# A change to a kernel

A Trainium2 kernel in Tile. Each change is traced through the code before it is run; then its result is given, and at the end why.

## The inputs

From the reference program:

~~~python
D_MODEL = 1024
BATCH = 1
SEQ = 256
DEPTH = 2
F32 = jnp.float32
CTX_LEN = 256
GRID_W = 64
N_EVEN = (DEPTH + 1) // 2
N_ODD = DEPTH // 2
N_MOD = 6
NORM_EPS = 1e-6
ML_HEADS = 4
ML_DH = 128
ML_W = ML_HEADS * ML_DH
ML_CHUNK = 64
AT_HEADS = 8
AT_KV = 2
AT_G = AT_HEADS // AT_KV
AT_DH = 64
AT_W = AT_HEADS * AT_DH
AT_KVW = AT_KV * AT_DH
Q_BLOCK = 128
ROPE_THETA = 10000.0
ROPE_NF = AT_DH // 4
EV_SPLITS = (ML_W, 2 * ML_W, 3 * ML_W, 4 * ML_W, 4 * ML_W + 4 * ML_HEADS,
             4 * ML_W + 4 * ML_HEADS + AT_W, 4 * ML_W + 4 * ML_HEADS + AT_W + AT_KVW)
EV_IN = 4 * ML_W + 4 * ML_HEADS + AT_W + 2 * AT_KVW
EV_MIX = ML_W + AT_W
S5_W = 512
S5_GSIZE = 16
S5_GROUPS = S5_W // S5_GSIZE
S5_N = 64
S5_CHUNK = 128
SSD_HEADS = 8
SSD_P = 64
SSD_W = SSD_HEADS * SSD_P
SSD_G = 2
SSD_N = 128
SSD_CONV = 3
SSD_CHUNK = 128
SSD_CONV_CH = SSD_W + 2 * SSD_G * SSD_N
OD_SPLITS = (S5_W, S5_W + SSD_W, S5_W + SSD_W + SSD_CONV_CH)
OD_MIX = S5_W + SSD_W
MOE_GROUPS = 4
~~~

The reference program's inputs, by name, type and shape:

~~~text
x: float32 [1, 256, 1024]
c: float32 [1, 1024]
ctx: float32 [1, 256, 1024]
c_ctx: float32 [1024]
ada_w: float32 [2, 1024, 6144]
ada_b: float32 [2, 6144]
norm_mix: float32 [2, 1024]
norm_ffn: float32 [2, 1024]
ev_w_in: float32 [1, 1024, 2832]
ev_w_out: float32 [1, 1024, 1024]
ml_gate_b: float32 [1, 16]
ml_norm: float32 [1, 512]
at_q_norm: float32 [1, 64]
at_k_norm: float32 [1, 64]
od_w_in: float32 [1, 1024, 2064]
od_w_out: float32 [1, 1024, 1024]
s5_a_re: float32 [1, 2, 32, 64]
s5_a_im: float32 [1, 2, 32, 64]
s5_log_dt: float32 [1, 2, 32]
s5_b_re: float32 [1, 2, 32, 64, 16]
s5_b_im: float32 [1, 2, 32, 64, 16]
s5_c_re: float32 [1, 2, 32, 16, 64]
s5_c_im: float32 [1, 2, 32, 16, 64]
s5_d: float32 [1, 512]
s5_glu_w: float32 [1, 512, 512]
s5_glu_b: float32 [1, 512]
ssd_conv_w: float32 [1, 3, 1024]
ssd_conv_b: float32 [1, 1024]
ssd_dt_bias: float32 [1, 2, 8]
ssd_a_log: float32 [1, 2, 8]
ssd_d: float32 [1, 8]
ssd_norm: float32 [1, 512]
moe_gr_w: float32 [2, 1024, 4]
moe_gr_b: float32 [2, 4]
moe_er_w: float32 [2, 1024, 16]
moe_er_b: float32 [2, 16]
moe_w_gate: float32 [2, 16, 1024, 512]
moe_w_up: float32 [2, 16, 1024, 512]
moe_w_down: float32 [2, 16, 512, 1024]
~~~

## The kernel

This version passes the check below. Parts that the changes do not touch are left out, as marked.

~~~python
import math
from itertools import chain, cycle
from contextlib import ExitStack, contextmanager
import concourse.bass as bass
import concourse.tile as tile
from concourse import mybir
from concourse._compat import with_exitstack
from concourse.bass import ds
F32 = mybir.dt.float32
F32R = mybir.dt.float32r
BF = mybir.dt.bfloat16
I32 = mybir.dt.int32
# ... lines 13 to 18 left out
D = 1024
KD = 8
T = 512
# ... lines 22 to 24 left out
class Net:
# ... lines 26 to 38 left out
    def phase(self, name, ps, **sb):
        with self.tc.tile_pool(name=name + "s", bufs=2, reuse_waits="tile") as self.sm, self.sub(name, **sb), \
                self.tc.tile_pool(name=name + "p", bufs=1, space=PSUM, reuse_waits="tile") as self.pp:
            self.npb = ps
            yield
# ... lines 44 to 46 left out
    def t(self, tag, shape, dt=F32):
        p, sb = next(x for x in reversed(self.pools) if tag in x[1])
        if isinstance(sb[tag], str):
            return self.t(sb[tag], shape, dt)
        if not isinstance(sb[tag], int):
            return self.t(next(sb[tag]), shape, dt)
        return p.tile(list(shape), dt, name=self.nm(tag), tag=tag, bufs=sb[tag])
    def skip(self, tag, n):
        for _ in range(n):
            self.t(tag, [128, 1])
    def ps(self, shape=(128, 512), tag="ps", dt=F32):
        if isinstance(self.npb[tag], str):
            tag = self.npb[tag]
        return self.pp.tile(list(shape), dt, name=self.nm("ps"), tag=tag, bufs=self.npb[tag])
    def split(self, hi, lo, src, eng=None):
# ... lines 62 to 83 left out
    def setup(self):
# ... lines 85 to 92 left out
        self.ident = c.tile([128, 128], F32, name="ident")
        nc.vector.tensor_scalar(self.ident, jp, 0.0, None, op0=ALU.is_equal)
# ... lines 95 to 103 left out
    def ada_part(self, l, v):
        nc = self.nc
        src = self.a["ada_w"][l].rearrange("(p k) f -> p k f", k=KD)
# ... lines 107 to 175 left out
        for _ in range(n):
# ... lines 177 to 179 left out
    def after(self, ins, *deps):
        for d in deps:
            self.tc.add_manual_dep(ins.ins, d.ins.name, mybir.DependencyInfo(mybir.DependencyClass.NoSync, mybir.DependencyReason.DATA),
                                   reason="slots")
# ... lines 184 to 210 left out
                p = self.ps(tag=("ps", "a", "b")[kp % 3])
# ... lines 212 to 227 left out
    def h1T(self, out, xT, sh, sc, chunked=False):
# ... lines 229 to 248 left out
class Even(Net):
# ... lines 250 to 274 left out
    def in_w(self, src, c0, c1, eng=None, lo="wl"):
        src, n = src.rearrange("(p k) f -> p k f", k=KD), c1 - c0
        return self.split_w([(lambda w, k=k: [(w, src[:, k:k + 4, c0:c1])]) for k in (0, 4)], n, ("wh", lo), eng)
    def split_w(self, loads, n, tags, eng=None, hold=()):
        hi, lo = (self.t(t, [128, KD, n], F32R) for t in tags)
        for h, f in enumerate(loads):
# ... lines 281 to 284 left out
            self.after(self.nc.scalar.copy(hi[:, k], w), *hold)
# ... lines 286 to 293 left out
    def attn_prep(self, ax, i, qT, kT, va):
        nc = self.nc
        ss = self.sm.tile([128, 10], F32, name=self.nm("qss"), tag="qss")
        for c0, h0, h1 in ((16, 0, 8), (528, 8, 10)):
            sq = self.t("s2", [128, 512])[:, :64 * (h1 - h0)]
# ... lines 299 to 304 left out
        qp = self.t("s2", [128, 512])
        kp = self.t("kp", [128, 128])
        for j, (c0, nh) in enumerate(((16, 8), (528, 2))):
            src = ax[:, c0:c0 + 64 * nh]
            dst = self.t("s2", [128, 512])[:, :64 * nh]
            sv, dv = (t.rearrange("p (h d) -> p h d", d=64) for t in (src, dst))
            if i < 2:
                nc.vector.tensor_mul(dv, sv, self.ag[:, j, None, :].to_broadcast([128, nh, 64]))
            else:
                t = self.t("s2", [128, 512])[:, :64 * nh]
                s4 = src.rearrange("p (h r s f) -> p h r s f", r=2, s=2, f=16)
# ... lines 316 to 321 left out
                nc.vector.tensor_add(dst, dst, t)
            if j:
                nc.vector.tensor_mul(kp.rearrange("p (h d) -> p h d", d=64), dv, rs[:, 8:10, None].to_broadcast([128, 2, 64]))
            else:
                nc.vector.tensor_mul(qp.rearrange("p (g v d) -> p v g d", v=2, g=4),
                                     dst.rearrange("p (v g d) -> p v g d", v=2, g=4),
                                     rs[:, 0:8].rearrange("p (v g) -> p v g", v=2)[:, :, :, None].to_broadcast([128, 2, 4, 64]))
        p = self.ps(tag="b")
        for g in range(4):
            nc.tensor.transpose(p[:, g * 128:(g + 1) * 128], qp[:, g * 128:(g + 1) * 128], self.ident)
        nc.scalar.copy(qT[:, :, i * 128:(i + 1) * 128], p.rearrange("p (g t) -> p g t", g=4))
        p = self.ps([128, 128], "b")
        nc.tensor.transpose(p, kp, self.ident)
        nc.scalar.copy(kT[:, i * 128:(i + 1) * 128], p)
        nc.gpsimd.tensor_copy(va[:, i, :], ax[:, 656:784])
    def attn(self, qT, kT, va, mixA):
        nc = self.nc
        for i in range(NT):
            nk = 2 if i < 2 else 4
            po = self.ps(tag="o")
            for g in range(4):
                pt = self.t("s4", [128, 2, 4, 128])
                for kv in range(2):
# ... lines 345 to 350 left out
                    pe = self.t("s2", [128, 512])
# ... lines 352 to 355 left out
                    for b in range(nk):
                        nc.tensor.transpose(p[:, b * 128:(b + 1) * 128], pe[:, b * 128:(b + 1) * 128], self.ident)
# ... lines 358 to 372 left out
    def ml_gates(self, gp):
        nc = self.nc
        p = self.ps(tag="b")
        for i in range(NT):
            nc.tensor.transpose(p[:, i * 128:(i + 1) * 128], gp[:, i, :], self.ident)
        f, lf, M = (self.t("s2", [36, T]) for i in range(3))
        am = self.t("s2", [128, T])
# ... lines 380 to 399 left out
        nM = [self.t("nM", [36, T], F32R) for _ in range(2)]
        self.split(nM[0], nM[1], M)
        p = self.ps(tag="b")
        for i in range(NT):
            nc.tensor.transpose(p[:, i * 128:(i + 1) * 128], am[:, i * 128:(i + 1) * 128], self.ident)
# ... lines 405 to 410 left out
    def mlstm(self, cols, nM, qT, kT, v1, hh):
# ... lines 412 to 414 left out
        for h in range(ML_H):
            W = []
# ... lines 417 to 438 left out
            for sb in range(4):
# ... lines 440 to 442 left out
                for d in range(2):
                    w, offs, _ = W[d]
                    for _, a, b in e_pieces(d, sb):
                        n, off = (b - a) * 128, offs[sb, a]
                        nc.vector.tensor_mul(w[:, off:off + n], w[:, off:off + n], s[:, a * 128 - t0:b * 128 - t0])
            for tb in range(4):
                pn = self.ps([128, 2, 129], "b")
                for d in range(2):
                    w, _, where = W[d]
# ... lines 452 to 460 left out
                t = self.t("s2", [128, 128])
# ... lines 462 to 464 left out
        def fin(mixM):
# ... lines 466 to 469 left out
            for tb in range(4):
                p = self.ps(tag="b")
                for h in range(ML_H):
                    nc.vector.tensor_scalar(hh[:, tb, h, :], hh[:, tb, h, :], r[:, tb, h:h + 1], None, op0=ALU.mult)
                    nc.tensor.transpose(p[:, h * 128:(h + 1) * 128], hh[:, tb, h, :], self.ident)
# ... lines 475 to 477 left out
    def even(self, hT, bg):
        nc, src = self.nc, self.a["ev_w_in"][0]
# ... lines 480 to 482 left out
        gp = self.t("s2", [128, NT, 128])
        nc.gpsimd.memset(gp, 0.0)
        ax = [self.t("s4", [128, 784]) for _ in range(NT)]
        for j, (c0, c1) in enumerate(((0, 262), (262, 524), (524, 784))):
            w = self.in_w(src, 2048 + c0, 2048 + c1)
# ... lines 488 to 494 left out
            self.bg(next(bg))
# ... lines 496 to 500 left out
        mixA = [self.t("mA", [128, 4, T], F32R) for _ in range(2)]
# ... lines 502 to 504 left out
        for i in range(NT):
            self.after(nc.gpsimd.dma_start(self.yd[i * 256:(i + 1) * 256].rearrange("(p n) (m f) -> p (n m) f", p=128, f=256),
# ... lines 507 to 509 left out
        for j, dst in enumerate((qT, kT)):
            for hp in range(2):
                w = self.in_w(src, 512 * j + 256 * hp, 512 * j + 256 * hp + 256)
                for h in range(2 * hp, 2 * hp + 2):
                    p = self.ps()
                    self.tra(p, hT, w, (h % 2) * 128)
                    if j:
                        nc.vector.tensor_scalar(dst[:, h, :], p, 128 ** -0.5, None, op0=ALU.mult)
                    else:
                        nc.scalar.copy(dst[:, h, :], p)
                self.bg(next(bg))
        v1 = self.t("m8", [128, NT, ML_H, 130])
        nc.gpsimd.memset(v1[:, :, :, 128:130], 1.0)
        for c in range(2):
            w = self.in_w(src, 1024 + 256 * c, 1280 + 256 * c)
# ... lines 525 to 528 left out
            self.bg(next(bg))
        hh = self.t("m8", [128, NT, ML_H, 128])
        fin = self.mlstm(cols, nM, qT, kT, v1, hh)
        for c in range(2):
            w = self.in_w(src, 1536 + 256 * c, 1792 + 256 * c)
# ... lines 534 to 540 left out
            self.bg(next(bg))
        mixM = [self.t("hT", [128, 4, T], F32R) for _ in range(2)]
# ... lines 543 to 545 left out
    def out_proj0(self, mix):
        wo = self.a["ev_w_out"][0]
        for ins in self.load_x():
            self.after(ins, self.lastW, self.lastP)
# ... lines 550 to 561 left out
    def out_proj(self, mm, l, tiles, hold):
# ... lines 563 to 568 left out
        for j, i in enumerate(tiles):
            r = 0 if i < 2 else 1
            ss = self.sm.tile([128, 4], F32, name=self.nm("ss"), tag="ss")
            for c4 in range(4):
                c = slice(c4 * 256, c4 * 256 + 256)
                p = self.ps([128, 256], ("ps", "a")[c4 % 2])
                self.lastM = mm(p, i, c4)
                with self.tc.high_priority():
                    t = self.t("s2", [128, 256])
# ... lines 578 to 584 left out
    def layer0(self):
        with self.phase("E", dict(ps=2, a=2, b=2, o=1, d=1), wh=2, wl=2), self.sub("Eh", hT=4), \
                self.sub("E1", s2=6, s4=4, scr=1), self.sub("Em", m8=4), self.sub("Ea", mA=2), \
# ... lines 588 to 590 left out
            for _ in range(8):
                next(first)
            self.load_x()
            for _ in range(8):
                next(first)
            xT = [self.t("m8", [128, 4, T]) for _ in range(2)]
            self.xnT(xT)
            next(first, None)
            self.bgw = chain(self.ada_b(0), self.ada_a(1), self.ada_b(1))
            mix = self.even(self.h1T(self.h1_tiles(), xT, *self.shsc[0]), EVEN_BG)
            self.out_proj0(mix)
EVEN_BG = (4, 4, 6, 6, 6, 6, 6, 6, 6, 6, 6)
def rope_table():
# ... lines 604 to 607 left out
    for r, pos in enumerate(((t // 64), (t % 64))):
        ang = pos.astype(np.float32)[:, None] * inv
        cs, sn = np.cos(ang.astype(np.float64)), np.sin(ang.astype(np.float64))
        b = 32 * r
        out[:, 0, b:b + 16] = cs
        out[:, 0, b + 16:b + 32] = cs
        out[:, 1, b:b + 16] = -sn
# ... lines 615 to 620 stand in the diff
        self.tri = c.tile([128, 128], BF, name="tri")
        nc.vector.tensor_scalar(self.tri, self.jp, 0.0, None, op0=ALU.is_gt)
        self.ones = c.tile([128, 128], BF, name="ones")
        nc.gpsimd.memset(self.ones, 1.0)
        self.slot = c.tile([128, 96], F32, name="slot")
        nc.gpsimd.iota(self.slot, pattern=[[1, 96]], base=1, channel_multiplier=0, allow_small_or_imprecise_dtypes=True)
# ... lines 627 to 644 left out
    def moe_prep(self, l, nt, conds, hold):
# ... lines 646 to 658 left out
        for c in conds[::-1]:
# ... lines 660 to 667 left out
            for v in (2, 1):
                self.after(nc.sync.dma_start(t[:, 2 - v, :], self.md[l][c:c + 1, v * D:(v + 1) * D].to_broadcast([128, D])), *hold)
            self.As[c] = t[:, 0, :], t[:, 1, :]
        self.lg = self.const.tile([128, nt, 20], F32, name=self.nm("lg"), tag="lg", bufs=1)
    def moe_norm(self, l, j, i, chunk, ss, last):
# ... lines 673 to 679 left out
        xT = self.t("s2", [128, 2, 128])
        for k in range(2):
            self.after(nc.tensor.transpose(q[:, k, :], x[:, chunk * 256 + k * 128:chunk * 256 + k * 128 + 128], self.ident), self.lastM)
        nc.vector.tensor_copy(xT, q)
        for k in range(2):
            kk = 2 * chunk + k
            nc.tensor.matmul(p, xT[:, k, :], self.rwA[c][:, kk, :], start=(kk == 0), stop=(kk == KD - 1))
# ... lines 687 to 710 left out
    def route(self, lg, nt):
# ... lines 712 to 742 left out
        pr_ = self.ps([128, nt + 1, 16], "tr")
# ... lines 744 to 769 left out
    def slots(self, nt, C, rnd, tag=""):
        nc, sm = self.nc, self.sm
        p = self.ps([C, 32], "tr")
# ... lines 773 to 791 left out
    def expert_w(self, l, e, eng=None):
        nc, a = self.nc, self.a
        eng, self.lastD = iter(eng or [nc.sync] * 6), []
        gu = [[self.t("w", [128, 4, 512]) for _ in range(2)] for _ in range(2)]
        wd = [self.t("w", [128, 2, D]) for _ in range(2)]
        for h in range(2):
            for t, nm in zip(gu, ("moe_w_gate", "moe_w_up")):
                self.lastD.append(next(eng).dma_start(t[h], a[nm][l, ds(e, 1)].rearrange("o (p h k) f -> p (o h) k f", h=2, k=4)[:, h]))
        for h in range(2):
            self.lastD.append(next(eng).dma_start(wd[h], a["moe_w_down"][l, ds(e, 1)].rearrange("o (h p k) f -> (o h) p k f", h=2, k=2)[h]))
        return (lambda k: gu[0][k // 4][:, k % 4, :], lambda k: gu[1][k // 4][:, k % 4, :], lambda h, k: wd[h][:, k, :])
    def gather(self, gi, C):
        nc = self.nc
        xg = self.t("xg", [C, D])
        self.lastG = nc.gpsimd.indirect_dma_start(out=xg, out_offset=None, in_=self.h2d[:, :],
                                                  in_offset=bass.IndirectOffsetOnAxis(ap=gi, axis=0))
        xv = xg.rearrange("q (d b) -> q b d", b=KD)
        xT = self.t("xT", [128, KD, C])
        for q in range(2):
            p = self.ps([128, 4, C], "x")
            for k in range(4):
                nc.tensor.transpose(p[:, k, :], xv[:, 4 * q + k, :], self.ident[:C, :C])
            if q:
                nc.scalar.copy(xT[:, 4:8, :], p)
            else:
                nc.vector.tensor_copy(xT[:, 0:4, :], p)
        return xT
    def expert_up(self, xT, ws, C, tag="s2"):
        nc = self.nc
        wg, wu, _ = ws
        P = self.ps(tag="gu")
        Q = self.ps([128, 256], "gu") if C > 64 else None
        for k in range(KD):
            for j in range(4):
                self.up = nc.tensor.matmul(P[32 * j:32 * j + 32, :], xT[:, k, 32 * (j % 2):32 * (j % 2) + 32], (wg, wu)[j // 2](k),
                                           start=(k == 0), stop=(k == KD - 1))
            for j in range(4 if C > 64 else 0):
                nc.tensor.matmul(Q[32 * j:32 * j + 32, :], xT[:, k, 64:96], (wg, wu)[j // 2](k)[:, (j % 2) * 256:(j % 2) * 256 + 256],
# ... lines 830 to 837 left out
    def expert_down(self, act, ws, si, C):
        nc, wd = self.nc, ws[2]
        tr = self.ps([128, 384], "tr")
        n1 = 384 if C > 64 else 256
        for n in range(4):
            h, kk = divmod(n, 2)
            nc.tensor.transpose(tr[:, n * 64:n * 64 + 64], act[0][:, h * 256 + kk:(h + 1) * 256:2], self.ident[0:64, 0:64])
        for kk in range(2 if C > 64 else 0):
            nc.tensor.transpose(tr[:, 256 + kk * 64:320 + kk * 64], act[1][:, kk::2], self.ident[0:64, 0:64])
        aT = self.t("aT", [128, 384])
        self.lastA = nc.vector.tensor_copy(aT[:, :n1], tr[:, :n1])
        O = self.ps(tag="o")
        O2 = self.ps([128, 256], "o") if C > 64 else None
        for n in range(4):
            h, kk = divmod(n, 2)
            for j in range(4):
                hf, b = divmod(j, 2)
                nc.tensor.matmul(O[32 * j:32 * j + 32, :], aT[:, n * 64 + 32 * b:n * 64 + 32 * b + 32], wd(h, kk)[:, hf * 512:hf * 512 + 512],
                                 start=(n == 0), stop=(n == 3))
            o = 256 + kk * 64 + 32 * h
            for c in range(4 if C > 64 else 0):
                nc.tensor.matmul(O2[32 * c:32 * c + 32, :], aT[:, o:o + 32], wd(h, kk)[:, c * 256:c * 256 + 256],
                                 start=(n == 0), stop=(n == 3))
        y = self.t("y2", [128, 512])
        nc.scalar.copy(y, O)
        self.scatter(y, si[0], 512)
        if C > 64:
            y = self.t("y1", [128, 256])
# ... lines 866 to 874 left out
    def overflow(self, l, tiles, C, ci, g=None):
# ... lines 876 to 879 left out
        with self.tc.If(cnt > C):
# ... lines 881 to 888 left out
            with self.tc.For_i(0, NE) as e:
# ... lines 890 to 894 left out
                for r in range(R):
                    xT = self.gather(gi[:, r:r + 1], C)
                    self.scats = []
                    self.expert_down(self.expert_up(xT, ws, C, "xg"), ws, [si[:, r, b:b + 1] for b in range(nb)], C)
            self.combine(tiles, l, g)
        self.yd, self.scats = yd, []
    def to_dram(self, l, nt):
        nc = self.nc
        self.yd = self.dr.tile([2 * nt * 128, D], F32, name=self.nm("yd"))
        z = self.t("xg", [128, D])
# ... lines 905 to 913 left out
    def last_rows(self, nt, C):
# ... lines 915 to 919 left out
        S = self.t("s2", [128, 512])
        p, pw = self.ps([C, nt, 128], "tr"), self.ps([C, 1], "x")
        for i in range(nt):
            o = S[:, i * 128:i * 128 + C]
            nc.vector.tensor_scalar(o, self.slot[:, :C], self.R1[:, i, e:e + 1], None, op0=ALU.is_equal)
            nc.tensor.transpose(p[:, i, :], o, self.ident)
            nc.tensor.matmul(pw, o, w[:, 0, i:i + 1], start=(i == 0), stop=(i == nt - 1))
        dst = self.t("dst", [C, nt * 128], F32R)
        nc.scalar.copy(dst, p.rearrange("c i t -> c (i t)"))
        sc = self.sm.tile([C, 1], F32, name=self.nm("wls"), tag="wls", bufs=1)
        nc.vector.tensor_copy(sc, pw)
        return dst, sc
    def last_down(self, act, wd, C, sc):
        nc = self.nc
        tr = self.ps([128, 384], "tr")
        for n in range(4):
            h, kk = divmod(n, 2)
            nc.tensor.transpose(tr[:, n * 64:n * 64 + 64], act[0][:, h * 256 + kk:(h + 1) * 256:2], self.ident[0:64, 0:64])
        for kk in range(2):
            nc.tensor.transpose(tr[:, 256 + kk * 64:320 + kk * 64], act[1][:, kk::2], self.ident[0:64, 0:64])
        aT = self.t("aT", [128, 4, C])
        nc.vector.tensor_copy(aT[:, :, 0:64], tr[:, 0:256].rearrange("p (n s) -> p n s", n=4))
        nc.vector.tensor_copy(aT[:, :, 64:96].rearrange("p (h k) s -> p h k s", h=2), tr[:, 256:384].rearrange("p (k h s) -> p h k s", k=2, h=2))
        y = self.t("w", [C, 2, D], F32R)
        y = [y[:, z, :] for z in range(2)]
        for hf in range(2):
            O, f = self.ps([C, 512], "o"), slice(512 * hf, 512 * hf + 512)
            for n in range(4):
                nc.tensor.matmul(O, aT[:, n, :], wd(*divmod(n, 2))[:, f], start=(n == 0), stop=(n == 3))
            nc.scalar.activation(y[0][:, f], O, AF.Copy, scale=sc)
# ... lines 950 to 956 stand in the diff
            self.wj, ci = self.route(self.lg, nt)
            self.ranks(nt)
            gi, si = self.slots(nt, C, 0)
            self.scats = []
            ws[1] = self.expert_w(l, 1, [nc.sync] * 3 + [nc.gpsimd] * 3)
            pre = self.lastD[3:]
            xT, gs = [], []
            for e in range(2):
                xT.append(self.gather(gi[:, e:e + 1], C))
                gs.append(self.lastG)
            for d in pre:
                self.after(d, gs[1])
            self.gathered = gs[1]
            act = None
            for e in range(NE):
                if e + 2 < NE:
                    with self.tc.high_priority(offset=200):
                        xT.append(self.gather(gi[:, e + 2:e + 3], C))
                if e not in ws:
                    ws[e] = self.expert_w(l, e)
                if e:
                    self.expert_down(act, ws[e - 1], [si[:, b, e - 1:e] for b in range(2)], C)
# ... lines 979 to 985 stand in the diff
            self.s5_cad()
            self.overflow(l, range(nt), C, ci)
            ys = [self.t("w", [128, 2, D]) for _ in range(6)]
            ys = ys[:2] + ys[4:]
            for j in range(nt):
                self.load_y([ys[j][:, k] for k in range(2)], j)
# ... lines 992 to 994 left out
            W = [self.t("xg", [128, nt, 128]) for _ in range(2)]
            for j in range(2):
                nc.gpsimd.tensor_mul(W[j], self.ident[:, None, :].to_broadcast([128, nt, 128]), self.wj[:, j, :, None].to_broadcast([128, nt, 128]))
            y15 = self.last_down(act, ws[NE - 1][2], C, sc)
            h0, h1 = slice(0, 512), slice(512, 1024)
            for i in range(nt):
                y, w, r = ys[i], self.wj[:, :, i:i + 1], i // 2
                x = self.x(i)
                p = [self.ps(tag="gu") for _ in range(2)]
                for hf, f in enumerate((h0, h1)):
                    for z in range(2):
                        nc.tensor.matmul(p[hf], dst[:, i * 128:(i + 1) * 128], y15[z][:, f], start=(z == 0), stop=(z == 1 and hf == 1))
# ... lines 1007 to 1010 left out
                t = self.t("s2", [128, 512])
# ... lines 1012 to 1014 left out
                t = self.t("s2", [128, 512])
# ... lines 1016 to 1022 left out
    def combine(self, tiles, l, g=None):
        nc, w = self.nc, self.wj
        for j, i in enumerate(tiles):
            y = [self.t("xg", [128, D]) for _ in range(2)]
# ... lines 1027 to 1049 left out
    def pick(self, e0, nt):
# ... lines 1051 to 1057 left out
        xT = self.t("xT", [128, KD, 256])
        for kp in range(KD // 2):
# ... lines 1060 to 1065 left out
            o = xT[:, 2 * kp:2 * kp + 2, :]
# ... lines 1067 to 1070 left out
        return [xT[:, :, 64 * i:64 * i + 64] for i in range(4)]
    def expert_tr(self, act):
        nc = self.nc
        tr = self.ps([128, 256], "o")
        for n in range(4):
            h, kk = divmod(n, 2)
            self.after(nc.tensor.transpose(tr[:, n * 64:n * 64 + 64], act[0][:, h * 256 + kk:(h + 1) * 256:2], self.ident[0:64, 0:64]), self.up)
        aT = self.t("aT", [128, 256])
        nc.vector.tensor_copy(aT, tr)
        return aT
    def expert_out(self, aT, ws, e, sc):
        nc, wd = self.nc, ws[2]
        dst = self.t("D", [128, 256], F32R)
        nc.vector.tensor_scalar(dst, self.trow, sc[:, 0, e:e + 1], None, op0=ALU.is_equal)
        O = self.ps(tag="o")
        for n in range(4):
            h, kk = divmod(n, 2)
            for j in range(4):
                hf, b = divmod(j, 2)
                nc.tensor.matmul(O[32 * j:32 * j + 32, :], aT[:, n * 64 + 32 * b:n * 64 + 32 * b + 32], wd(h, kk)[:, hf * 512:hf * 512 + 512],
# ... lines 1091 to 1094 left out
        return y, dst
    def expert_sum(self, r, acc, first, last):
        y, dst = r
        for j in range(len(acc)):
            for z in range(2):
                for hf in range(2):
                    h = slice(64 * hf, 64 * hf + 64)
                    self.nc.tensor.matmul(acc[j][hf], dst[h, j * 128:(j + 1) * 128], y[z][h, :], start=(first and z == 0), stop=(last and z == 1))
    def moe1(self, out):
        nc, nt, C = self.nc, 2, 64
        self.yd = None
        with self.phase("M1", dict(gu=2, x=1, o=1, acc=4, tr="o"), wb=2), self.sub("M1h", hs=2), self.sub("M1e", we=2), \
                self.sub("M1d", xT=2, S=2, s2=3, aT=2, yh=2, yl=2, D=2, tr=1, y2="yh", xg="w", cy="w"), self.sub("M1a", wa=8), \
                self.sub("M1c", wc=4, w=cycle(["wc"] * 4 + ["wa"] * 8 + ["wb"] * 2 + ["we"] * 2)):
            with self.tc.high_priority(offset=2000):
                ws = {0: self.expert_w(1, 0, [nc.gpsimd] * 4 + [nc.sync] * 2)}
            self.trow = self.t("tr", [128, 256])
# ... lines 1112 to 1114 left out
            self.hs = [self.t("hs", [128, nt, D], F32R) for _ in range(2)]
# ... lines 1116 to 1120 left out
            xT = self.pick(0, nt)
            sc = self.slot_cols(nt, self.wj)
            acc = [[self.ps(tag="acc") for _ in range(2)] for _ in range(nt)]
            act, res = None, []
            for e in range(NE + 2):
                if e < NE:
                    if e % 4 == 2 and e + 2 < NE:
                        xT += self.pick(e + 2, nt)
# ... lines 1129 to 1134 left out
                if e < NE - 1:
                    act = self.expert_up(xT[e], ws[e], C)
                if 0 < e <= NE:
                    aT = self.expert_tr(prev)
                if e > 1:
                    self.expert_sum(res.pop(0), acc, e == 2, e == NE + 1)
                if 0 < e <= NE:
                    res.append(self.expert_out(aT, ws[e - 1], e - 1, sc))
                if e == NE - 1:
                    act = self.expert_up(xT[e], ws[e], C)
            self.overflow(1, (2, 3), C, ci, {1: g})
            for j in range(nt):
                for hf in range(2):
                    f = slice(512 * hf, 512 * hf + 512)
                    t = self.t("s2", [128, 512])
# ... lines 1150 to 1157 left out
class Odd(Moe):
    def sm_t(self, shape, tag, dt=F32, bufs=1):
        return self.sm.tile(list(shape), dt, name=self.nm(tag), tag=tag, bufs=bufs)
    def exp_acc(self, out, x):
        nc, sh = self.nc, list(x.shape)
        t = [self.sm_t(sh, f"ea{i}") for i in range(3)]
        ki = self.sm_t(sh, "eai", I32)
# ... lines 1165 to 1177 left out
    def log1p(self, out, e):
        nc, sh = self.nc, list(e.shape)
        z, z2, p = (self.sm_t(sh, f"lp{i}") for i in range(3))
# ... lines 1181 to 1188 left out
    def sincos(self, s, c, th):
        nc, sh = self.nc, list(th.shape)
        k, r, q = (self.sm_t(sh, f"sc{i}") for i in range(3))
# ... lines 1192 to 1206 left out
        e[0].tensor_mul(t[0], a[1], b[1])
        e[0].tensor_sub(o[0], o[0], t[0])
        e[1].tensor_mul(o[1], a[-1], b[0])
        e[1].tensor_mul(t[1], a[0], b[1])
        (e[1].tensor_sub if len(a) > 2 else e[1].tensor_add)(o[1], o[1], t[1])
    def odd_loads(self):
# ... lines 1213 to 1219 stand in the diff
                    ld(self.br[g * 64:(g + 1) * 64, j, d * 16:(d + 1) * 16, :],
                                        a[nm][0, d, g * 16:(g + 1) * 16].rearrange("h n c -> n h c"))
        self.raw = self.t("raw", [32, 2, 128])
        for j, nm in enumerate(("s5_a_re", "s5_a_im")):
            for d in range(2):
                ld(self.raw[d * 16:(d + 1) * 16, j, :].rearrange("h (g n) -> h g n", g=2),
                                    a[nm][0, d].rearrange("(g h) n -> h g n", g=2))
        self.ld = self.sm_t([128, 2, 16], "s5ld", bufs=1)
        for g in range(2):
            ld(self.ld[g * 64:(g + 1) * 64], a["s5_log_dt"][0:1, :, g * 16:(g + 1) * 16].to_broadcast([64, 2, 16]))
    def s5_params(self):
        nc, raw, br, ld = self.nc, self.raw, self.br, self.ld
        p = self.ps([128, 2, 32], "tr")
        for j in range(2):
            nc.tensor.transpose(p[:, j, :], raw[:, j, :], self.ident[:32, :32])
        A = self.sm_t([128, 2, 32], "s5A", bufs=1)
        nc.vector.tensor_copy(A, p)
        dt, x = self.sm_t([128, 32], "s5dt", bufs=1), self.sm_t([128, 2, 32], "s5x", bufs=1)
        self.exp_acc(dt, ld.rearrange("p d h -> p (d h)"))
        nc.vector.tensor_mul(x, A, dt[:, None, :].to_broadcast([128, 2, 32]))
        mag, sn, cs = (self.sm_t([128, 32], f"s5m{i}", bufs=1) for i in range(3))
# ... lines 1241 to 1243 left out
        for r in range(2):
            self.after(nc.gpsimd.memset(pw[:, 0, r, :], 1.0 - r), self.gathered)
        nc.vector.tensor_mul(pw[:, 1, 0, :], mag, cs)
        nc.vector.tensor_mul(pw[:, 1, 1, :], mag, sn)
        t = self.sm_t([128, 4, 32], "s5t", bufs=1)
# ... lines 1249 to 1252 left out
        den, u, w = (self.sm_t([128, 32], f"s5z{i}", bufs=1) for i in range(3))
        z = self.sm_t([128, 2, 32], "s5z", bufs=1)
# ... lines 1255 to 1258 left out
        am = self.sm_t([128, 32], "s5am", bufs=1)
# ... lines 1260 to 1271 left out
        self.ct = bc[:, 1].rearrange("p r (d h) c -> p r d h c", d=2)
        tt = self.t("cy", [128, 32, 16])
        zb = [z[:, r, :, None].to_broadcast([128, 32, 16]) for r in range(2)]
        self.cmul([bb[:, 0], bb[:, 1]], zb, [br[:, 0], br[:, 1]], tt)
        self.lam = lam = self.t("lam", [128, 5, 2, 4, 16])
        sq = self.sm_t([128, 2, 2, 32], "s5sq", bufs=1)
# ... lines 1278 to 1287 left out
    def s5_v(self, d):
        V = [self.t("v", [128, 16, 8, 16]) for _ in range(2)]
        tmp = self.t("cy", [128, 16, 8, 16])
# ... lines 1291 to 1299 left out
    def s5_min(self, V, tags):
        nc, mi = self.nc, []
        for r in range(2):
            m = self.t(tags[r], [128, 16, 128])
            for q in range(4):
                p = self.ps(tag="gu")
                for j in range(4):
                    nc.tensor.transpose(p[:, j * 128:(j + 1) * 128], V[r][:, 4 * q + j].rearrange("p s c -> p (s c)"), self.ident)
                nc.scalar.copy(m[:, 4 * q:4 * q + 4, :].rearrange("p h n -> p (h n)"), p)
# ... lines 1309 to 1322 stand in the diff
        for k, e in enumerate(eng):
            h = slice(16 * k // n, 16 * (k + 1) // n)
            sh = [128, 16 // n, 8, 16]
            b = [self.pw[:, 1:9, j, d * 16:(d + 1) * 16].rearrange("p e h -> p h e")[:, h, :, None].to_broadcast(sh) for j in range(2)]
            c = [self.ct[:, j, d, h, None, :].to_broadcast(sh) for j in range(2)]
            t = self.t(tags[1], sh)
# ... lines 1329 to 1331 left out
            yield
# ... lines 1333 to 1337 left out
    def s5_intra(self, tb):
# ... lines 1339 to 1342 left out
        for x in range(4):
            for gp in range(2):
                p = self.ps([128, 240], "ps")
# ... lines 1346 to 1349 left out
                for q in range(4):
                    gh = 4 * x + q
                    o = p[32 * q:32 * q + 32]
                    for d in range(2):
                        for r in range(2):
                            c0 = self.ct[h, r, d, gh, :]
# ... lines 1356 to 1364 left out
                yield
# ... lines 1366 to 1369 left out
        yield
    def s5_out(self, d, tag):
        ca = [self.t(tag, [128, 16, 8, 16]) for _ in range(2)]
# ... lines 1373 to 1375 left out
    def s5_skew(self):
        mt = [self.t(tag, [128, 4, 4, 128]) for tag in ("E", "LL")]
# ... lines 1378 to 1394 left out
    def s5_u(self, hT, w):
        nc = self.nc
        u2 = [self.t(tag, [64, 16, 8, 16]) for tag in ("xsT", "nz")]
        U = self.const.tile([128, 32, 64], F32, name="U", tag="x", bufs=2)
        for hf in range(2):
# ... lines 1400 to 1411 left out
            for q in range(2):
                p = self.ps([128, 8, 64], "b")
                for j in range(8):
                    nc.tensor.transpose(p[:, j, :], u2[hf][:, 8 * q + j].rearrange("p s c -> p (s c)"), self.ident[:64, :64])
# ... lines 1416 to 1418 left out
    def s5_x(self, d, mi, U, xs):
        nc = self.nc
        for r in range(2):
            for q in range(2):
                p = self.ps([128, 8, 64], ("a", "b")[q])
                for j in range(8):
                    gh = 8 * q + j
                    for gp in range(2):
                        self.after(nc.tensor.matmul(p[gp * 64:gp * 64 + 64, j, :], mi[r][:, gh, gp * 64:gp * 64 + 64],
# ... lines 1428 to 1436 left out
    def s5_scan(self, xs):
# ... lines 1438 to 1447 left out
        for l in range(5):
            w = 2 << l
            for c in range(0, SEGS, 4 * w):
                n = min(4, SEGS // w)
                step(l, x[:, :, c + w // 2 - 1:c + n * w:w], x[:, :, c + w - 1:c + n * w:w], n, "s2" if n > 1 else "sct")
# ... lines 1453 to 1458 left out
    def s5_y(self, U, xs, tb):
        nc = self.nc
        pg = self.pg = [self.ps(tag="a") for _ in range(2)]
        for n in range(5):
            for x in range(4):
                for gp in range(2):
                    h = slice(gp * 64, gp * 64 + 64)
                    for q in range(4):
# ... lines 1467 to 1477 left out
                        self.after(self.lastY, self.lastI)
                if x % 2:
                    yield
    def s5_gelu(self):
        nc, pg = self.nc, self.pg
        g2 = self.t("xsT", [128, 2, 1024])
# ... lines 1484 to 1488 left out
        for hf in range(2):
            p = self.ps(tag="b")
            for t in range(4):
                nc.tensor.transpose(p[:, t * 128:(t + 1) * 128], gl[:, 4 * hf + t].rearrange("p g x c -> p (g x c)"), self.ident)
# ... lines 1493 to 1499 left out
    def glu_w(self):
        nc, a = self.nc, self.a
        bc = self.sm_t([128, 4], "glub", bufs=1)
# ... lines 1503 to 1513 left out
    def s5_glu(self, gT, w, mix):
        nc, (wp, bc) = self.nc, w
        for r in range(4):
# ... lines 1517 to 1519 left out
            s = self.t("s2", [128, 256])
            nc.scalar.activation(s, p, AF.Sigmoid, bias=bc[:, r:r + 1])
            nc.vector.tensor_mul(mix[:, r, :].rearrange("p (k t) -> p t k", t=8), s.rearrange("p (t k) -> p t k", t=8), gT[:, r])
    def ssd_consts(self):
        nc, a = self.nc, self.a
# ... lines 1525 to 1537 stand in the diff
    def ssd_loads(self):
        nc, a = self.nc, self.a
        self.dtb = self.sm_t([128, 16], "dtb", bufs=1)
        nc.sync.dma_start(self.dtb, a["ssd_dt_bias"].rearrange("l d h -> l (d h)").to_broadcast([128, 16]))
        self.sdk = self.sm_t([128, 8], "sdk", bufs=1)
        nc.sync.dma_start(self.sdk, a["ssd_d"].to_broadcast([128, 8]))
        dk = self.sm_t([128, 8], "s5dk", bufs=1)
# ... lines 1545 to 1547 left out
        idq = self.sm_t([128, 16], "s5id", bufs=1)
        nc.vector.tensor_reduce(idq, self.ident.rearrange("p (q z c) -> p c q z", q=4, z=2)[:, :, :, 0], axis=AX.X, op=ALU.add)
        self.dk = dk, idq
    def conv(self, hT, blk, out, t0=0):
# ... lines 1552 to 1555 left out
        t = self.t("s2", [128, 512])[:, :n]
# ... lines 1557 to 1561 left out
    def ssd_dt(self, hT, R):
        nc = self.nc
        wr = self.sm_t([128, KD, 16], "wdr", bufs=1)
# ... lines 1565 to 1573 left out
        dr = self.t("s2", [32, 512])
        nc.vector.tensor_copy(dr, p[0:32, :])
        p = self.ps([128, NT, 2, 16], "o")
        for i in range(NT):
            nc.tensor.transpose(p[:, i].rearrange("p j e -> p (j e)"), dr[:, i * 128:(i + 1) * 128], self.ident[:32, :32])
        R["dt"] = dt = self.sm_t([128, NT, 16], "dt", bufs=1)
        nc.vector.tensor_reduce(dt, p.rearrange("p n j e -> p n e j"), axis=AX.X, op=ALU.add)
        nc.vector.tensor_add(dt, dt, self.dtb[:, None, :].to_broadcast([128, NT, 16]))
        mn, e, l = (self.sm_t([128, NT, 16], f"dt{i}", bufs=1) for i in range(3))
# ... lines 1583 to 1588 left out
        dA = self.sm_t([128, NT, 16], "dA", bufs=1)
# ... lines 1590 to 1594 left out
        R["acs"] = acs = self.sm_t([128, NT, 16], "acs", bufs=1)
        nc.vector.tensor_copy(acs[:, :, 0:8], p[:, 0, :, 0:8])
        nc.vector.tensor_copy(acs[:, :, 8:16], p[:, 1, :, 8:16])
        R["cd"] = cd = self.sm_t([128, NT, 16], "cd", bufs=1)
        nc.scalar.activation(cd, p[:, 2], AF.Exp)
        R["de"] = de = self.sm_t([128, NT, 16], "de", bufs=1)
# ... lines 1601 to 1604 left out
        R["ea"] = ea = self.sm_t([128, NT, 16], "ea", bufs=1)
        nc.scalar.activation(ea, acs, AF.Exp)
        p = self.ps([16, 256], "o")
        for i in range(2):
            nc.tensor.transpose(p[:, i * 128:(i + 1) * 128], acs[:, 2 + i, :], self.ident)
        ar = self.t("s2", [16, 256])
# ... lines 1611 to 1616 left out
    def ssd_L(self, R):
        nc, LL = self.nc, self.t("LL", [128, 2, 8, 128])
        for i in range(2):
# ... lines 1620 to 1628 left out
            R["ab"][i] = LL[:, i]
            nc.gpsimd.tensor_add(LL[:, i], *L)
    def ssd_in(self, hT, R):
        nc = self.nc
        xsT = self.t("xsT", [128, 4, T])
        R["xs"] = xs = self.t("v", [128, NT, 512])
        for b in range(4):
            self.conv(hT, b, xsT[:, b, :])
        for i in range(NT):
            p = self.ps(tag=("a", "b")[i % 2])
            for b in range(4):
                nc.tensor.transpose(p[:, b * 128:(b + 1) * 128], xsT[:, b, i * 128:(i + 1) * 128], self.ident)
# ... lines 1641 to 1650 left out
        for i in range(0, NT, 2):
            p = self.ps([128, 2, 2, 128], "a")
            for ii in range(2):
                for g in range(2):
                    nc.tensor.transpose(p[:, ii, g, :], BT[:, g, (i + ii) * 128:(i + ii + 1) * 128], self.ident)
# ... lines 1656 to 1668 left out
        for i in range(2):
            p = self.ps(tag="a")
            for b in range(4):
                nc.tensor.transpose(p[:, b * 128:(b + 1) * 128], zT[:, b, i * 128:(i + 1) * 128], self.ident)
            nc.scalar.copy(z[:, i, :], p)
    def ssd(self, R, mix):
# ... lines 1675 to 1677 left out
        sts = self.t("xsT", [128, 2, 2, 512])
        for d in range(2):
            order = (0, 1, 2) if d == 0 else (1, 0, 3)
            st = sts[:, d]
            for n, i in enumerate(order):
                xw = self.t("s2", [128, 512])
# ... lines 1684 to 1692 left out
                else:
                    q = st[:, 0, :]
                    t = self.t("s2", [128, 512])
# ... lines 1696 to 1699 left out
            yield
        ss = self.sm_t([128, 2], "sss", bufs=1)
        ys = []
        for i in range(2):
# ... lines 1704 to 1713 left out
            y = self.t("s2", [128, 512])
# ... lines 1715 to 1718 left out
            yield
        for i, y in enumerate(ys):
            for d in range(2):
# ... lines 1722 to 1725 left out
                t = self.t("s2", [128, 512])
# ... lines 1727 to 1729 left out
            yield
        for i, y in enumerate(ys):
            nc.vector.tensor_mul(y, y, R["z"][:, i, :])
            scr = self.t("s2", [128, 512])
            nc.scalar.activation(scr, y, AF.Square, accum_out=ss[:, i:i + 1])
        v, r = self.sm_t([128, 2], "sv"), self.sm_t([128, 2], "sr")
        nc.vector.tensor_scalar(v, ss, 1.0 / 512, EPS, op0=ALU.mult, op1=ALU.add)
        self.rsqrt(r, v)
        for i, y in enumerate(ys):
            nc.vector.scalar_tensor_tensor(y, y, r[:, i:i + 1], self.sng, op0=ALU.mult, op1=ALU.mult)
            p = self.ps()
            for k in range(4):
                self.lastS = nc.tensor.transpose(p[:, k * 128:(k + 1) * 128], y[:, k * 128:(k + 1) * 128], self.ident)
            nc.scalar.copy(mix[:, :, i * 128:(i + 1) * 128], p.rearrange("p (k t) -> p k t", k=4))
            yield
    def odd_consts(self):
        nc = self.nc
        c = self.t("oc", [128, 5, 128])
        for j, (op, s) in enumerate(((ALU.is_ge, None), (ALU.is_le, None), (ALU.is_lt, NEG), (ALU.is_gt, NEG))):
            if s:
                nc.vector.tensor_scalar(c[:, j, :], self.jp, 0.0, s, op0=op, op1=ALU.mult)
            else:
                nc.vector.tensor_scalar(c[:, j, :], self.jp, 0.0, None, op0=op)
        nc.gpsimd.memset(c[:, 4, :], 1.0)
# ... lines 1754 to 1768 stand in the diff
            self.sV.append(self.s5_v(d))
            yield
        self.mi = []
        for d in range(2):
            yield from self.s5_min(self.sV[d], ("v" if d else "LL", "v"))
# ... lines 1774 to 1776 left out
        for r in range(2):
            yield from self.s5_ca(0, r, (("v", "xsT")[r], "raw"), [self.nc.vector] * 4)
    def layer1(self):
        nc = self.nc
        with self.phase("O", dict(ps=3, a=2, b=2, o=1), s2=5, s4=2, nz=1, scr=1, acsb=1, m8="nz"), \
                self.sub("O9", xs=1, oc=1, sct=2):
            xT = self.t("xs", [128, KD, T])
            with self.sub("O0"):
                xT = [xT[:, 0:4], xT[:, 4:8]]
                self.xnT(xT, True)
                self.skip("v", 3)
                for _ in chain(self.s5_ca(1, 0, ("v", "nz"), [nc.vector] * 2), self.s5_ca(1, 1, ("xsT", "nz"), [nc.gpsimd] * 2)):
                    pass
                self.s5_cad()
            with self.sub("OA", hT=4, w=2, zT="s4"):
                with self.sub("O1", wh=2, wl=1):
                    hT = self.h1_tiles()
                    w = self.u_w(0)
                    self.h1T(hT, xT, *self.shsc[1], True)
# ... lines 1796 to 1808 left out
            with self.sub("OC", ca=2, wp=1, E=1, sk="s2"):
# ... lines 1810 to 1813 left out
                steps = dict(S=self.ssd(R, mixS), I=self.s5_intra(tb), Y=self.s5_y(U, xs, tb))
                for step in STEPS:
                    next(steps[step], None)
# ... lines 1817 to 1819 left out
    def out_w1(self):
        nc, wo = self.nc, self.a["od_w_out"][0]
        ws = []
        for c in range(4):
            w, f = self.t("v", [128, KD, 256]), slice(256 * c, 256 * c + 256)
            for x in range(8):
                self.after(nc.sync.dma_start(w[16 * x:16 * x + 16, 0:4], wo[64 * x:64 * x + 64, f].rearrange("(q c) f -> c q f", q=4)), self.lastS)
# ... lines 1827 to 1836 left out
def trunk_kernel(ctx: ExitStack, tc: tile.TileContext, a, out):
# ... lines 1838 to 1841 left out
    with net.sub("bg", bc=1, pw=1, lam=1, cw=1, aneg=1), net.sub("bv", v=4, LL=1, xsT=1):
# ... lines 1843 to 1845 left out
_INS = ["x", "c", "ctx", "c_ctx", "ada_w", "ada_b", "norm_mix", "norm_ffn",
        "ev_w_in", "ev_w_out", "ml_gate_b", "ml_norm", "at_q_norm", "at_k_norm",
        "od_w_in", "od_w_out", "s5_a_re", "s5_a_im", "s5_log_dt", "s5_b_re", "s5_b_im", "s5_c_re", "s5_c_im",
        "s5_d", "s5_glu_w", "s5_glu_b",
        "ssd_conv_w", "ssd_conv_b", "ssd_dt_bias", "ssd_a_log", "ssd_d", "ssd_norm",
# ... lines 1851 to 1866 left out
~~~

## The check

Each version is built for the chip and then run in the instruction-level simulator with its race detector on. The run must end, and the outputs must be finite and agree with the reference within bounds. A version can fail by a data race, a semaphore race, a deadlock, NaN or inf, wrong values, a read of memory that it has not written, or a refusal by the build. The simulator fills memory that was never written with NaN and refuses most reads of bytes that still belong to an earlier tile. Tile gives a tile its slot at its first write; tiles of one tag take their slots in the order in which the code first writes them, while other ready work may be reordered; a deadlock over slots is found when the kernel is built.

## Change 1, to the kernel above

~~~diff
--- before.py
+++ after.py
@@ -615,6 +615,7 @@
         out[:, 1, b + 16:b + 32] = sn
     return out
 NE = 16
+BESIDE = (1, 1, 1, 1, 1, 1, 2, 2, 3, 3, 4, 4, 6, 5, 0, 0)
 class Moe(Even):
     def moe_consts(self):
         nc, c = self.nc, self.const
@@ -950,7 +951,7 @@
             nc.vector.scalar_tensor_tensor(y[1][:, f], O, sc, y[0][:, f].bitcast(F32), op0=ALU.mult, op1=ALU.subtract)
         return y
     def moe0(self):
-        with self.phase("M0", dict(x=1, gu=4, tr=1, o=2, ps="gu"), xg=3, xT=2, s2=4, aT=2, y2=2, y1=2, raw=1, ctr=1, dst="raw", cy=cycle(["LL", "xsT"])), \
+        with self.phase("M0", dict(x=1, gu=4, tr=1, o=2, ps="gu"), xg=3, xT=2, s2=4, aT=2, y2=2, y1=2, raw=1, dst="raw", cy="xsT"), \
                 self.sub("M0b", wb=5), self.sub("M0a", wa=5, w=chain(["wa"] * 5 + ["v"] * 4, cycle(["wb"] * 5 + ["wa"] * 5))):
             nc, nt, C, l, beside = self.nc, NT, 96, 0, self.odd_tables()
             ws = {0: self.expert_w(l, 0)}
@@ -979,7 +980,7 @@
                 act = self.expert_up(xT[e], ws[e], C)
                 if e == 14:
                     dst, sc = self.last_rows(nt, C)
-                for _ in range(3):
+                for _ in range(BESIDE[e]):
                     next(beside, None)
             for _ in beside:
                 pass
@@ -1213,7 +1214,8 @@
         a = self.a
         def ld(o, i):
             self.after(self.nc.gpsimd.dma_start(o, i), self.gathered)
-        self.br = self.t("cy", [128, 2, 32, 16])
+        t = self.t("LL", [128, 2, 1024])
+        self.br, self.cr = t[:, 0].rearrange("p (j h c) -> p j h c", j=2, c=16), t[:, 1].rearrange("p (j q f) -> p j q f", j=2, q=4)
         for j, nm in enumerate(("s5_b_re", "s5_b_im")):
             for d in range(2):
                 for g in range(2):
@@ -1309,14 +1311,17 @@
                 yield
             mi.append(m)
         self.mi.append(mi)
-    def s5_c(self, j, q):
-        nc, d = self.nc, q // 2
-        src = self.a[("s5_c_re", "s5_c_im")[j]][0, d].rearrange("(g h) c n -> (h c) g n", g=2)
-        t = self.t("ctr", [128, 2, 64])
-        self.after(nc.gpsimd.dma_start(t, src[(q % 2) * 128:(q % 2) * 128 + 128]), self.gathered)
-        p = self.ps([128, 128], "tr")
-        nc.tensor.transpose(p, t.rearrange("p g n -> p (g n)"), self.ident)
-        nc.scalar.mul(self.ct[:, j].rearrange("p d h c -> p (d h c)")[:, q * 128:(q + 1) * 128], p, (1.0, -1.0)[j])
+    def s5_c_loads(self, j):
+        for q in range(4):
+            src = self.a[("s5_c_re", "s5_c_im")[j]][0, q // 2].rearrange("(g h) c n -> (h c) g n", g=2)
+            self.after(self.nc.gpsimd.dma_start(self.cr[:, j, q].rearrange("p (g n) -> p g n", g=2),
+                                                src[(q % 2) * 128:(q % 2) * 128 + 128]), self.gathered)
+    def s5_c(self, j):
+        nc = self.nc
+        p = self.ps([128, 4, 128], "tr")
+        for q in range(4):
+            self.after(nc.tensor.transpose(p[:, q, :], self.cr[:, j, q], self.ident), self.up)
+        nc.scalar.mul(self.ct[:, j].rearrange("p d h c -> p (d h c)"), p.rearrange("p q f -> p (q f)"), (1.0, -1.0)[j])
     def s5_ca(self, d, r, tags, eng):
         ca, t = self.t(tags[0], [128, 16, 8, 16]), None
         n = len(eng)
@@ -1525,13 +1530,14 @@
         cr = self.t("cy", [4, D])
         nc.gpsimd.dma_start(cr[0:3, :], a["ssd_conv_w"][0])
         nc.gpsimd.dma_start(cr[3:4, :], a["ssd_conv_b"])
+        al = self.sm_t([128, 16], "alog", bufs=1)
+        self.after(nc.gpsimd.dma_start(al, a["ssd_a_log"].rearrange("l d h -> l (d h)").to_broadcast([128, 16])), self.gathered)
+        yield
         p = self.ps([128, 8, 4], "tr")
         for b in range(8):
-            nc.tensor.transpose(p[:, b, :], cr[:, b * 128:(b + 1) * 128], self.ident[:4, :4])
+            self.after(nc.tensor.transpose(p[:, b, :], cr[:, b * 128:(b + 1) * 128], self.ident[:4, :4]), self.up)
         self.cw = self.t("cw", [128, 8, 4])
         nc.vector.tensor_copy(self.cw, p)
-        al = self.sm_t([128, 16], "alog", bufs=1)
-        self.after(nc.gpsimd.dma_start(al, a["ssd_a_log"].rearrange("l d h -> l (d h)").to_broadcast([128, 16])), self.gathered)
         self.aneg = self.t("aneg", [128, 16])
         self.exp_acc(self.aneg, al)
         nc.vector.tensor_scalar(self.aneg, self.aneg, -1.0, None, op0=ALU.mult)
@@ -1754,15 +1760,19 @@
         self.tri0, self.tri1, self.drop0, self.drop1, self.onesf = (c[:, j, :] for j in range(5))
     def odd_tables(self):
         self.odd_loads()
-        for _ in range(3):
+        yield
+        for j in range(2):
+            self.s5_c_loads(j)
             yield
         self.s5_params()
         yield
+        ssd_consts = self.ssd_consts()
+        next(ssd_consts)
+        yield
         for j in range(2):
-            for q in range(4):
-                self.s5_c(j, q)
-                yield
-        self.ssd_consts()
+            self.s5_c(j)
+            yield
+        next(ssd_consts, None)
         yield
         self.sV = []
         for d in range(2):
~~~

### Trace

1. Hunks in order.
 (a) `BESIDE`, sixteen integers.
 (b) Phase "M0": tag `ctr` goes; `cy` changes from a cycle over LL and xsT to the alias "xsT".
 (c) The expert loop advances `beside` by `BESIDE[e]` instead of 3.
 (d) `odd_loads`: `br` becomes half of one LL tile [128, 2, 1024]; the other half is the new `self.cr`.
 (e) `s5_c` splits into `s5_c_loads(j)`, four gpsimd DMAs, and `s5_c(j)`, four transposes into one "tr" tile [128, 4, 128] plus one scalar multiply.
 (f) `ssd_consts` becomes a generator, with its `alog` DMA moved above the yield and its transposes tied to `self.up`.
 (g) `odd_tables` is reordered.

2. Views of the LL tile. `t[:, 0]` has 1024 elements; "(j h c)" with j=2, c=16 gives h=32, so `br` is [128, 2, 32, 16], the old shape. `s5_params` uses `br[:, 0]` and `br[:, 1]` as [128, 32, 16], matching `tt`. `t[:, 1]` with j=2, q=4 gives f=128. The tile takes 2*1024*4 = 8192 bytes per partition. Another LL user, `self.t(tags[r], [128, 16, 128])`, is also 8192 bytes, so that slot does not grow. Dropping `ctr` gives space back.

3. Is every byte of `cr` written before it is read? For each j, `s5_c_loads` runs q = 0..3. The source row block is 128 of the 256 (h c) rows, with g=2 and n=64, so the destination `cr[:, j, q]` viewed as [128, 2, 64] is full. `s5_c(j)` reads `cr[:, j, q]` for the same four q. Loads come at generator steps 2 and 3, reads at steps 6 and 7; both carry the same tile, so Tile orders them. The `br` half is written by the unchanged j, d, g loops over `[g*64:(g+1)*64, j, d*16:(d+1)*16, :]`, which cover 2 x 2 x 2 blocks, all of it.

4. Does the merged evacuation put values where the four old ones did? Old: column block q*128 of the flattened `ct[:, j]` received the transpose of block q. New: `p[:, q, :]` flattened as "(q f)" has block q at q*128, and the destination is the whole 512-element row. Sign `(1.0, -1.0)[j]` is kept. PSUM: 4*128*4 = 2048 bytes, exactly one bank. Each transpose is a 128x128 fp32 with the full identity, and all 512 columns are written before the scalar read. PSUM to SBUF by ScalarE is legal.
 Four transposes share a bank; the Trainium skill's PSUM page calls such packing fine because nothing accumulates.

5. `ct` exists when `s5_c` runs? Its assignment `self.ct = bc[:, 1].rearrange(...)` is in `s5_params`, step 4; first use is step 6.

6. Hand count of the generator. Step 1 `odd_loads`; 2, 3 the two C loads; 4 `s5_params`; 5 first half of `ssd_consts`; 6, 7 `s5_c`; 8 rest of `ssd_consts`; 9, 10 `s5_v`; 11 to 26 `s5_min` (2 directions x 2 r x 4 q = 16); then lines 1774 to 1776, left out; then `s5_ca` with four engine entries for two r, 8 yields. The visible total is 34.
 BESIDE running sum: 6 after e=5, 8 after e=6, 10 after e=7, 13, 16, 20, 24, 30, 35 after e=13.

7. Does it matter that this ends before e=14? Yes: `last_rows` at e=14 writes `dst`, an alias of "raw", one buffer, and `dst` lives until the final matmuls. `s5_ca` also takes temporaries from "raw". A temporary asked for after `dst` would need a slot that is not released until much later, with `s5_cad` needing the result first. With 34 visible yields, 35 advances finish the eight `s5_ca` pieces in e=12 and e=13, even if the hidden lines hold one yield. The residual `for _ in beside` then allocates nothing visible. Line 1774 to 1776 contents are not printed, so more than one yield there cannot be excluded, but nothing printed shows it.

8. `cy` as xsT alone: can two live tiles want the one slot? Printed takers during M0 in order: `tt` (step 4), `cr` of `ssd_consts` (written step 5, last read by transposes at step 8), `tmp` at steps 9 and 10, then xsT itself for the second `s5_ca`. `tt`'s last printed use is the `cmul` inside step 4. The convolution `cr` must finish before `tmp` at step 9: step 8 does `next(ssd_consts, None)`, which issues the transposes. Each first write follows the last reader of its predecessor in code, so the chain unwinds. Lines 1260 to 1271 and 1278 to 1287 are left out.

9. LL order: the combined tile, then `m` of direction 0, r=0 at steps 11 to 14. Last readers of the combined tile are steps 4 and 7. It is released before `m` is needed. None of the other printed `cy` requests takes LL any longer.

10. Tag "v": expert weights 0 and 1 take its four slots through `["v"] * 4`. Their consumers are `expert_down` at e=1 and e=2; V begins at e=7. Then V0 and V1 fill four, `m` (d=0, r=1) takes V0[0]'s slot after r=0 has read it, the d=1 matrices take V0[1]'s and V1[0]'s, and `ca` takes V1[1]'s. Each predecessor has been read by then.

11. "tr" has one bank. At e=5: `expert_down` for expert 4 writes tr and `lastA` copies it; `expert_up(5)` sets `self.up`; then `s5_c(0)` transposes, evacuated by scalar; next `expert_down` for expert 5. Can the new edge to `self.up` close a cycle? The edge target is already issued earlier in code on the same PE queue and needs nothing from these transposes. At e=6 two tr tiles follow (steps 7 and 8), each evacuated before the next. No cycle follows. The edges are NoSync on one engine, adding order only; data waits on the DMAs are Tile's.

12. The generator `ssd_consts`: `next` runs both `cr` DMAs and `alog`, second `next(…, None)` runs to its end, writing `cw` and `aneg`. Rows 0..2 and 3 of `cr` fill all four partitions that are transposed with `ident[:4, :4]`. `alog` is a separate one-buffer tile, written at step 5 and read at step 8. `self.gathered` is set before the loop, hence before step 1; `self.up` is set by `expert_up` before any step at that e.

13. "gu" with up to six `s5_min` or `s5_ca` pieces in one trip: each `s5_min` tile is copied to `m` by ScalarE at once, so the four banks rotate; at e=12 steps 25 and 26 use two, the rest none in print.

14. Weighing: shapes, coverage, tag order and PSUM bank use all close. The riskiest new access is the "raw" slot shared by `s5_ca` and `dst`, closed by the sum 35 at e=13 against 34 visible yields; next is `xsT` as the single `cy` slot, closed by `next(ssd_consts, None)` ahead of `s5_v`. If a fault exists it would most likely be a slot deadlock from hidden lines. The forecast is a pass.

Verdict before the run: it passes the check (chance of passing: 85 in 100).

### Result

The version passed the check.

## Why change 1 passed

A near version deadlocked:

~~~text
DeadlockException: Deadlock detected!
Tile xsT_1486_8341 (needed by I-8343, InstTensorTensor from kernel.py::1334) is waiting for a slot of tag 'xsT' of pool 'bv' (bufs=1); all of that tag's slots are held by xsT_1196_6696.
Tile raw_1238_7006 (needed by I-7008, InstTensorTensor from kernel.py::1335) is waiting for a slot of tag 'raw' of pool 'M0' (bufs=1); all of that tag's slots are held by raw_1220_6865.
If the tiles on a line above must be live at the same time, raise bufs= for their tag or give some of them another tag.
  line 1873, in kernel: with tile.TileContext(nc) as tc:
~~~

From that version to this one:

~~~diff
--- before.py
+++ after.py
@@ -616,5 +616,5 @@
     return out
 NE = 16
-BESIDE = (1, 1, 1, 1, 1, 1, 2, 2, 3, 3, 3, 4, 5, 5, 0, 0)
+BESIDE = (1, 1, 1, 1, 1, 1, 2, 2, 3, 3, 4, 4, 6, 5, 0, 0)
 class Moe(Even):
     def moe_consts(self):
~~~

The tightest place is the one-slot tag "raw" in "M0", which `dst="raw"` shares with the scratch tiles of `s5_ca(0, r, ..., "raw")`. `last_rows` takes `dst` at e=14; the matmuls on `dst[:, i * 128:(i + 1) * 128]` near the end of `moe0` release it. So every "raw" scratch tile must be taken before e=14.

`odd_tables` shows 34 yields, the last eight from `s5_ca`. The passing `BESIDE` sums to 35 through e=13; the near tuple sums to 33. There at least one `s5_ca` piece ran in `for _ in beside:`, after `dst`.

The message shows it: raw_1238_7006 waits for the slot held by raw_1220_6865, likely `dst` under its alias. The lines it blames, 1334 for xsT and 1335 for raw, are left out; they are the first and second lines after `t = self.t(tags[1], sh)` in `s5_ca`. xsT_1486_8341 waits behind xsT_1196_6696, likely the unfinished second `s5_ca` output, so this is a consequence.

The late piece stands before `self.overflow(...)`, whose `tc.If` cannot interleave with outside work, and the `dst` readers stand after it. That likely closes the cycle. The deciding rule, from the message and the check, is that a tag's slots pass in the order of first writes in the code. Hence `4, 4, 6, 5` in place of `3, 4, 5, 5` is what protects the slot.

On a chip. No chip run of this version is shown, and a pass in the simulator leaves that open.

The trace in hindsight. The forecast was right. Step 7 decided it: it named the shared "raw" slot, the late release of `dst` and the need to finish before e=14, using step 6's counts of 34 and 35, which recount correctly.

Step 10 is false in "Their consumers are expert_down at e=1 and e=2": expert 0 gets one "v" tile, a `wd` half read by `expert_down` at e=1, while expert 1's three are two gate halves and one up half, read by `expert_up` at e=1. Its conclusion stands, since V begins at e=7.

Step 7's doubt over left-out yields is settled as far as this: the 35 advances suffice, so those lines hold at most one. Steps 8 and 13 also passed over left-out lines; the build's success closes their slot questions.

To carry over. When a change re-paces a generator beside a loop, sum the advances against its yields up to the iteration where a long-lived tile takes a one-slot tag that the generator also uses.
